# A change to a kernel

A Trainium2 kernel in Tile for eight cores. Each change is traced through the code before it is run; then its result is given, and at the end why.

## The inputs

From the reference program:

~~~python
D_MODEL = 2048
BATCH = 1
SEQ = 256
DEPTH = 2
HEAD_DIM = 128
BRANCH_HEADS = 4
BRANCH_WIDTH = BRANCH_HEADS * HEAD_DIM
N_BRANCH = 4
A_KV_HEADS = 2
A_HALF_WINDOW = 128
B_WIN_ROWS = 8
B_WIN_COLS = 16
C_PATTERNS = ((128, 1), (512, 4), (2048, 16))
C_GROUPS = len(C_PATTERNS)
C_KV_HEADS = BRANCH_HEADS
D_KV_HEADS = 2
GRID_W = 64
ROPE_THETA = 10000.0
Q_BLOCK = 128
NORM_EPS = 1e-6
F32 = jnp.float32
IN_SPLITS = (
    BRANCH_WIDTH, A_KV_HEADS * HEAD_DIM, A_KV_HEADS * HEAD_DIM, BRANCH_WIDTH,
    BRANCH_WIDTH, BRANCH_WIDTH, BRANCH_WIDTH, BRANCH_WIDTH,
    C_GROUPS * BRANCH_WIDTH, C_KV_HEADS * HEAD_DIM, C_KV_HEADS * HEAD_DIM, BRANCH_WIDTH,
    BRANCH_WIDTH, D_KV_HEADS * HEAD_DIM, D_KV_HEADS * HEAD_DIM, BRANCH_WIDTH,
    N_BRANCH * D_MODEL,
)
IN_WIDTH = sum(IN_SPLITS)
IN_OFFSETS = tuple(int(o) for o in np.cumsum(IN_SPLITS)[:-1])
kernel_name = 'hybrid_gated_four_mixer_encoder'
_drawn_inputs = setup_float32
def setup_float32(seed: int = 0) -> dict:
    key = jax.random.key(0)
    ks = jax.random.split(key, 11)
    nrm = jax.random.normal
    return {
        'x': nrm(ks[0], (BATCH, SEQ, D_MODEL), F32),
        'norm_g': 1.0 + 0.02 * nrm(ks[1], (DEPTH, D_MODEL), F32),
        'w_in': nrm(ks[2], (DEPTH, D_MODEL, IN_WIDTH), F32) * D_MODEL ** -0.5,
        'gate_b': 0.1 * nrm(ks[3], (DEPTH, N_BRANCH, D_MODEL), F32),
        'a_sink': 0.5 * nrm(ks[4], (DEPTH, BRANCH_HEADS), F32),
        'b_rpb': 0.1 * nrm(ks[5], (DEPTH, BRANCH_HEADS, 2 * B_WIN_ROWS - 1, 2 * B_WIN_COLS - 1), F32),
        'd_q_norm': 1.0 + 0.02 * nrm(ks[6], (DEPTH, HEAD_DIM), F32),
        'd_k_norm': 1.0 + 0.02 * nrm(ks[7], (DEPTH, HEAD_DIM), F32),
        'w_branch': nrm(ks[8], (DEPTH, N_BRANCH, BRANCH_WIDTH, D_MODEL), F32) * BRANCH_WIDTH ** -0.5,
        'w_out': nrm(ks[9], (DEPTH, D_MODEL, D_MODEL), F32) * D_MODEL ** -0.5,
        'final_norm_g': 1.0 + 0.02 * nrm(ks[10], (D_MODEL,), F32),
    }
def setup_float32(seed=0):
    import zlib
    import numpy as np
    out = dict(_drawn_inputs(seed))
    spreads = {}
    factors = {'norm_g': 8.0,
     'gate_b': 8.0,
     'a_sink': 8.0,
     'b_rpb': 6.749,
     'd_q_norm': 8.0,
     'd_k_norm': 8.0,
     'final_norm_g': 2.865}
    for name, (base, spread) in spreads.items():
        noise = np.random.default_rng([zlib.crc32(name.encode()), seed]).standard_normal(out[name].shape)
        drawn = base * np.exp(spread * noise) if base else spread * noise
        out[name] = __import__('jax').numpy.asarray(drawn.astype(out[name].dtype))
    for name, factor in factors.items():
        out[name] = (out[name] * factor).astype(out[name].dtype)
    return out
def setup_inputs():
    return {k: jnp.asarray(v).astype(jnp.bfloat16) for k, v in setup_float32(0).items()}
~~~

## The kernel

This version passes the check below. Parts that the changes do not touch are left out, as marked.

~~~python
import ml_dtypes
import numpy as np
import concourse.bass as bass
import concourse.tile as tile
from concourse import mybir
BF = mybir.dt.bfloat16
F16 = mybir.dt.float16
F32 = mybir.dt.float32
AF = mybir.ActivationFunctionType
ALU = mybir.AluOpType
AX = mybir.AxisListType
GROUP = [list(range(8))]
ALL = ("core_a", "core_b", "hbm")
SCALE = 128.0 ** -0.5
NEG = -1.0e30
ZMIN = -41.5
EPS = 1e-6
def input_shard_spec():
    return {
        "gate_b": (None, None, ALL),
        "w_branch": (None, None, None, ALL),
        "w_out": (None, None, ALL),
        "final_norm_g": (ALL,),
    }
# ... lines 25 to 77 left out
def kernel(tc, ins, outs):
    nc = tc.nc
    x, w_in = ins["x"], ins["w_in"]
    V, S, P, T, Q = nc.vector, nc.scalar, nc.gpsimd, nc.tensor, nc.sync
# ... lines 82 to 94 left out
    def pick(c_off, t2_off):
        return Q.snap(c_off * not2 + t2_off * is2)
    import contextlib
    with contextlib.ExitStack() as st:
        cst = st.enter_context(tc.sbuf_pool(name="cst", bufs=1))
        wpl = st.enter_context(tc.sbuf_pool(name="wpl", bufs=1))
        wk = st.enter_context(tc.sbuf_pool(name="wk", bufs=2))
        psp = st.enter_context(tc.psum_pool(name="psp", bufs=4))
        psa = st.enter_context(tc.psum_pool(name="psa", bufs=4))
        def pj(shape=(128, 256), dt=F32, name="pj"):
            t = psp.tile([128, 512], dt, name=name, tag="pj")
            return t[:, 0:256] if len(shape) == 2 else t[:].rearrange("p (a f) -> p a f", a=2)
        def pa(shape=(128, 512), dt=F32, name="pa"):
            return psa.tile(list(shape), dt, name=name, tag="pa")
        idb = cst.tile([128, 128], BF, name="idb")
        vg = cst.tile([16, 128], BF, name="vg")
        ones = cst.tile([128, 128], F32, name="ones")
        onesb = cst.tile([128, 128], BF, name="onesb")
        V.memset(onesb[:], 1.0)
        V.memset(ones[:], 1.0)
        vr = cst.tile([40, 128], BF, name="vr")
        xs = cst.tile([128, 2, 2048], BF, name="xs", tag="big8")
        xv = x[0].rearrange("(b p) d -> p b d", p=128)
        def load_x(eng, c):
            eng.dma_start(out=xs[:, :, c * 512:(c + 1) * 512], in_=xv[:, :, c * 512:(c + 1) * 512])
        load_x(Q, 0)
        S.dma_start(out=idb[:], in_=eye_d[:, :])
        S.dma_start(out=vg[:], in_=ins["norm_g"][0].rearrange("(k p) -> k p", p=128))
        for c in range(1, 4):
            load_x(S, c)
        W = {}
# ... lines 126 to 128 left out
        def pace(d):
            for other in ([loads[-3]] if len(loads) >= 3 else []) + ([gate_on[0]] if gate_on[0] is not None else []):
                tc.add_manual_dep(d.ins, other.ins.name,
                                  mybir.DependencyInfo(mybir.DependencyClass.Sync, mybir.DependencyReason.DATA),
                                  reason="pace")
            loads.append(d)
        def fetch(w, c, src, h, paced):
            d = Q.dma_start(out=w[:, h, :, c], in_=src.rearrange("(r e p) c -> e p r c", e=2, p=128)[h])
            if paced:
                pace(d)
            between[0]()
        def load_unit(l, key, off, paced=True):
            w = wpl.tile([128, 2, 8, 128], BF, name=f"w{key}{l}", tag="wu", bufs=6)
            for e in range(2):
                fetch(w, slice(0, 128), w_in[l, :, bass.ds(off, 128)], e, paced)
            W[l, key] = w
        def chunk(l, key, e):
            if (l, key) not in W:
                W[l, key] = wpl.tile([128, 2, 8, 128], BF, name=f"w{key}{l}", tag="wu", bufs=6)
            fetch(W[l, key], slice(0, 128), w_in[l, :, bass.ds(offs[key], 128)], e, True)
        def load_pair(l, key, off, paced=True):
            w = wpl.tile([128, 2, 8, 256], BF, name=f"w{key}{l}", tag="wp", bufs=6)
            for e in range(2):
                fetch(w, slice(0, 256), w_in[l, :, bass.ds(off, 256)], e, paced)
            W[l, key] = w
        def load_two(l, key, off0, off1, paced=True):
            w = wpl.tile([128, 2, 8, 256], BF, name=f"w{key}{l}", tag="wp", bufs=6)
            for i, o in enumerate((off0, off1)):
                for e in range(2):
                    fetch(w, slice(i * 128, (i + 1) * 128), w_in[l, :, bass.ds(o, 128)], e, paced)
            W[l, key] = w
        offs = {}
        offs["q0"] = pick(ctb, dd + p128 * 2)
        offs["k0"] = pick(ctb + 1536, dd + p128 + 512)
        offs["q1"] = pick(ctb + 512, dd + p128 * 2 + 128)
        offs["q2"] = pick(ctb + 1024, t128 + 1536)
        offs["k1"] = pick(t128 + 3072, t128 + 2048)
        offs["v0"] = pick(ctb + 2048, dd + p128 + 768)
        offs["v1"] = pick(Q.snap(((pid % 4) // 2) * 6656) + p128 * 2 + 1152, t128 + 2560)
# ... lines 168 to 170 left out
        def load_wb(l, paced=True):
            wb = wpl.tile([128, 16, 256], BF, name=f"wb{l}", tag="wp", bufs=6)
            wbv = ins["w_branch"][l].rearrange("n (m p) d -> p (n m) d", p=128)
            for e in range(2):
                d = Q.dma_start(out=wb[:, e * 8:e * 8 + 8], in_=wbv[:, e * 8:e * 8 + 8])
                if paced:
                    pace(d)
            W[l, "wb"] = wb
        def load_wo(l, paced=True):
            wo = wpl.tile([128, 2, 8, 256], BF, name=f"wo{l}", tag="wp", bufs=6)
            for e in range(2):
                fetch(wo, slice(0, 256), ins["w_out"][l], e, paced)
            W[l, "wo"] = wo
        for key in ("q0", "k0", "q1"):
            load_unit(0, key, offs[key], False)
        Q.dma_start(out=vr[0:16, :], in_=ins["gate_b"][:, :, :].rearrange("l n (b p) -> (l n b) p", p=128))
        Q.dma_start(out=vr[18:20, :], in_=ins["d_q_norm"][:, :])
        Q.dma_start(out=vr[20:22, :], in_=ins["d_k_norm"][:, :])
        Q.dma_start(out=vr[16:18, :], in_=ins["norm_g"][1, bass.ds(own, 256)].rearrange("(k p) -> k p", p=128))
        load_unit(0, "k1", offs["k1"], False)
        tab = cst.tile([128, 1032], F32, name="tab")
        Q.dma_start(out=tab[:], in_=tab_d[bass.ds(pid, 1)].rearrange("o p w -> (o p) w"))
        vc = cst.tile([128, 40], F32, name="vc")
        hh = [cst.tile([128, 8, 256], F16, name=f"hh{i}", tag=f"hh{i}") for i in range(2)]
        hl = [cst.tile([128, 8, 256], F16, name=f"hl{i}", tag=f"hl{i}") for i in range(2)]
        ssq = cst.tile([128, 2], F32, name="ssq")
        g0c = cst.tile([128, 16], F32, name="g0c")
        warm = pj(name="warm")
        xts = {}
        def x_transpose(c):
            xts[c] = [pa([128, 4, 256], BF, name="xta"), psp.tile([128, 4, 256], BF, name="xtb", tag="pj")]
            for xt in xts[c]:
                for kk in (0, 2, 1, 3):
                    for b in range(2):
                        T.transpose(xt[:, kk, b * 128:(b + 1) * 128], xs[:, b, (c * 4 + kk) * 128:(c * 4 + kk + 1) * 128], idb[:])
        def x_split(ks):
            for k in ks:
                xa, xb = xts[k // 4]
                S.activation(hh[k // 8][:, k % 8], xa[:, k % 4], AF.Copy, scale=g0c[:, k:k + 1])
                V.scalar_tensor_tensor(hl[k // 8][:, k % 8], xb[:, k % 4], g0c[:, k:k + 1], hh[k // 8][:, k % 8], ALU.mult, ALU.subtract)
        def x_squares():
            for b in range(2):
                jk = wk.tile([128, 2048], BF, name="jk", tag="ev20", bufs=1)
                S.activation(jk[:], xs[:, b], AF.Square, accum_out=ssq[:, b:b + 1])
        ones16 = cst.tile([128, 128], F16, name="ones16")
        idf = tab[:, 768:896]
        perm = [tab[:, 0:128], tab[:, 128:256]]
        idh = cst.tile([128, 128], F16, name="idh")
        idr = cst.tile([128, 128], BF, name="idr")
        perm16 = cst.tile([128, 2, 128], F16, name="perm16")
        id5 = cst.tile([128, 128], F32, name="id5")
        col = lambda c: tab[:, 896 + c:897 + c]
        gbh = cst.tile([128, 16], F32, name="gbh")
        g1s = cst.tile([128, 2], F32, name="g1s")
        nc32 = cst.tile([128, 1], F32, name="nc32")
        g2s = cst.tile([128, 2], F32, name="g2s")
        rope2 = cst.tile([128, 2, 256], F32, name="rope2")
        sink, m2, gqs, tq = [], [], [], {}
        msk = cst.tile([128, 3, 2, 256], BF, name="msk")
        rpb = ins["b_rpb"]
        bias = [cst.tile([128, 2, 4, 64], BF, name=f"br{l}") for l in range(2)]
        skr = cst.tile([128, 2, 2], BF, name="skr")
        xo = cst.tile([128, 2, 256], BF, name="xo")
        gfb = cst.tile([128, 256], BF, name="gfb")
        def load_bias(l, r):
            src = bass.AP(rpb.tensor if hasattr(rpb, "tensor") else rpb,
                          Q.snap((pid % 4) * 465 + (l * 1860 + (7 - r) * 31 + 15 - 63)),
                          [[1, 64], [31, 4], [1, 64]])
            Q.dma_start(out=bias[l][(r % 2) * 64:(r % 2) * 64 + 64, r // 2], in_=src)
        def load_sink():
            Q.dma_start(out=skr[:], in_=bass.AP(ins["a_sink"].tensor if hasattr(ins["a_sink"], "tensor") else ins["a_sink"],
                                                Q.snap((pid % 2) * 2), [[0, 128], [4, 2], [1, 2]]))
# ... lines 243 to 247 left out
        between[0] = lambda: small.pop(0)() if small else None
        load_unit(0, "q2", offs["q2"], False)
        load_two(0, "v", offs["v0"], offs["v1"], False)
        load_unit(0, "z", offs["z"], False)
        for n in range(4):
            load_pair(0, f"g{n}", offs["g", n], False)
        load_wb(0, False)
        load_wo(0, False)
        load_unit(1, "q0", offs["q0"], False)
        def rope_tables(l):
            gq, gp = gqs[l]
            eng = P if l else V
            tabs = cst.tile([128, 4, 256], F32, name=f"rt{l}", tag="rt")
            for a in range(2):
                eng.tensor_scalar(tabs[:, 2 * a], tab[:, 256:512], gq[:, a:a + 1], None, ALU.mult)
                eng.tensor_scalar(tabs[:, 2 * a + 1], tab[:, 512:768], gp[:, a:a + 1], None, ALU.mult)
            return tabs
        def setup_vectors():
            vT = pa([128, 40], BF, name="vT")
            T.transpose(vT[:, 16:38], vr[0:22, :], idb[0:22, 0:22])
            V.tensor_copy(out=vc[:, 16:38], in_=vT[:, 16:38])
            V.memset(ones16[:], 256.0)
            for l in range(2):
                gq = cst.tile([128, 2], F32, name=f"gq{l}")
                for a, r in enumerate((34 + l, 36 + l)):
                    V.tensor_scalar(gq[:, a:a + 1], vc[:, r:r + 1], col(3), col(4), ALU.mult, ALU.add)
                gqs.append(gq)
        def setup():
            V.tensor_copy(out=idh[:], in_=idf)
            V.tensor_copy(out=idr[:], in_=tab[:, 904:1032])
            V.tensor_copy(out=perm16[:], in_=tab[:, 0:256].rearrange("p (a q) -> p a q", a=2))
            P.tensor_scalar(id5[:], idf, 1.0 / 32, None, ALU.mult)
            P.tensor_scalar(gbh[:], vc[:, 16:32], -1.0, None, ALU.mult)
            P.tensor_scalar(g1s[:], vc[:, 32:34], 1.0 / 16, None, ALU.mult)
            for l in range(2):
                sk = cst.tile([128, 3, 2], F32, name=f"sk{l}")
                V.memset(sk[:], NEG)
                for s in range(2):
                    for b in range(2):
                        V.tensor_scalar(sk[:, s, b:b + 1], skr[:, l, s:s + 1], col(5), col(6), ALU.mult, ALU.add)
                nsk = cst.tile([128, 3, 2], F32, name=f"nsk{l}")
                V.tensor_scalar(nsk[:], sk[:], -1.0, None, ALU.mult)
                sink.append((sk, nsk))
                mb = cst.tile([128, 2, 256], BF, name=f"mb{l}")
# ... lines 292 to 295 left out
                gp_ps = pa([128, 2], name="gp")
                T.matmul(gp_ps[:], lhsT=perm[0], rhs=gq[:], start=True, stop=True)
                gp = cst.tile([128, 2], F32, name=f"gpp{l}")
                V.tensor_copy(out=gp[:], in_=gp_ps[:])
# ... lines 300 to 305 left out
        xoT = cst.tile([128, 2, 256], BF, name="xoT")
        xog = cst.tile([128, 2, 256], F32, name="xog", tag="jx")
        def residual():
            xo_ps = pa([128, 2, 256], BF, name="xops")
            for eb in range(2):
                for b in range(2):
                    T.transpose(xo_ps[:, eb, b * 128:(b + 1) * 128], xo[:, b, eb * 128:(eb + 1) * 128], idb[:])
            V.tensor_copy(out=xoT[:], in_=xo_ps[:])
            for eb in range(2):
                P.tensor_scalar(xog[:, eb], xoT[:, eb], g1s[:, eb:eb + 1], None, ALU.mult)
        def make_rstd(ss, scale, l):
            ms = wk.tile([128, 2], F32, name=f"ms{l}", tag="ms_", bufs=1)
            V.tensor_scalar(ms[:], ss, 1.0 / (2048 * scale), EPS / scale, ALU.mult, ALU.add)
            dg = wk.tile([128, 2, 128], F32, name=f"dg{l}", tag="dg_", bufs=1)
            for b in range(2):
                V.tensor_scalar(dg[:, b], idf, ms[:, b:b + 1], None, ALU.mult)
            rp = pa([128, 256], name="rp")
            T.matmul(rp[:], lhsT=ones[:], rhs=dg[:].rearrange("p b q -> p (b q)"), start=True, stop=True)
            R = wk.tile([128, 256], F32, name=f"R{l}", tag="R_", bufs=1)
            S.activation(R[:], rp[:], AF.Ln)
            S.activation(R[:], R[:], AF.Exp, scale=-0.5)
            Ri = wk.tile([128, 256], F32, name=f"Ri{l}", tag="R2_", bufs=1)
            V.tensor_scalar(Ri[:], rp[:], col(1), None, ALU.mult)
            rc = wk.tile([128, 2], F32, name=f"rc{l}", tag="rc_", bufs=1)
            S.activation(rc[:], ms[:], AF.Ln)
            S.activation(rc[:], rc[:], AF.Exp, scale=-0.5)
            return rc, R, Ri
        def gather(cc, i, ev, send, pat):
            inc = cc.remote_dma_broadcast_einops(ev, send, remote_sem=cc.sems[i], repeat=pat)
            return lambda: cc.wait_inc(cc.sems[i], inc, acquire=[ev])
        def layer(l, hT, hL, hB, rstd, xres, exchange, before=None):
            lo = hL is not None
            QD = F32 if l == 0 else F16
            UD = F32 if l == 0 else F16
            SD = F16 if l == 0 else BF
            one_ = ones16 if l == 0 else onesb
            order = [*range(0, 16, 2), *range(1, 16, 2)] if l == 0 else list(range(16))
            def part(ps, w, h, src, c0=0, lo=False):
                for k in order[8 * h:8 * h + 8]:
                    T.matmul(ps, lhsT=w[:, k % 2, k // 2, c0:c0 + 128], rhs=src(k), start=(k == order[0] and src is hT),
                             stop=(k == order[-1] and (src is hL or not lo)))
            def unit(ps, w, c0, lo=False):
                for h in range(2):
                    for src in ((hT, hL) if lo else (hT,)):
                        part(ps, w, h, src, c0, lo)
            def new():
                return pj([128, 256], name="u")
            def rope_a(ps, key, kind):
                U = wk.tile([128, 256], UD, name=f"U{key}", tag="U", bufs=3)
                S.activation(U[:], ps[:], AF.Copy)
                sq = None
                if kind < 2:
                    sq = wk.tile([128, 256], SD, name=f"sq{key}", tag="sq", bufs=2)
                    S.activation(sq[:], ps[:], AF.Square, scale=1.0 / 16 if l == 0 else 1.0)
                return U, sq
            def rope_b(us, key, kind, scale, other=None):
                U, sq = us
                _, R, Ri = rstd()
                pp = pa([128, 512], name="pp")
                sel = 0 if kind < 2 else 1
                if kind < 2:
                    T.matmul(pp[:, 256:512], lhsT=one_[:], rhs=sq[:], start=True, stop=True)
                T.matmul(pp[:, 0:256], lhsT=perm[sel] if l == 0 else perm16[:, sel], rhs=U[:], start=True, stop=True)
                if kind < 2:
                    ct, sn = tq[l][:, 2 * kind], tq[l][:, 2 * kind + 1]
                    rf = wk.tile([128, 256], F32, name=f"rf{key}", tag="rf", bufs=2)
                    V.scalar_tensor_tensor(rf[:], pp[:, 256:512], col(0), Ri[:], ALU.mult, ALU.add)
                    S.activation(rf[:], rf[:], AF.Ln)
                    S.activation(rf[:], rf[:], AF.Exp, scale=-0.5)
                else:
                    ct, sn = rope2[:, 0], rope2[:, 1]
                    rf = R
                t1 = wk.tile([128, 256], F32, name=f"t1{key}", tag="t1", bufs=2)
                t2 = wk.tile([128, 256], F32, name=f"t2{key}", tag="t2", bufs=2)
                P.tensor_tensor(out=t1[:], in0=U[:], in1=ct, op=ALU.mult)
                V.tensor_tensor(out=t2[:], in0=pp[:, 0:256], in1=sn, op=ALU.mult)
                V.tensor_tensor(out=t1[:], in0=t1[:], in1=t2[:], op=ALU.add)
                o = wk.tile([128, 256], QD, name=f"r{key}{l}", tag=f"r{key}", bufs=1)
                if other is None:
                    V.scalar_tensor_tensor(o[:], t1[:], scale, rf[:], ALU.mult, ALU.mult)
                else:
                    V.tensor_tensor(out=t1[:], in0=t1[:], in1=rf[:], op=ALU.mult)
                    V.scalar_tensor_tensor(o[:], t1[:], col(7), other[:], ALU.mult, ALU.add)
                return o
            nm = wk.tile([128, 3, 2], F32, name=f"nm{l}", bufs=1)
            ls = wk.tile([128, 3, 2], F32, name=f"ls{l}", bufs=1)
            Pm = wk.tile([128, 3, 2, 256], F16, name=f"P{l}", tag="P", bufs=1)
            def scores(j, q, k):
                sp = pa([128, 2, 256], name="sp")
                mk = msk[:, j] if j < 2 else m2[l][:]
                for b in range(2):
                    T.matmul(sp[:, b], lhsT=(idb if j < 2 else idr)[:], rhs=mk[:, b], start=True, stop=False)
                    T.matmul(sp[:, b], lhsT=q[:, b * 128:(b + 1) * 128], rhs=k[:], start=False, stop=True)
                V.tensor_reduce(nm[:, j], sp[:], AX.X, ALU.max, negate=True)
                V.tensor_tensor(out=nm[:, j], in0=nm[:, j], in1=sink[l][1][:, j], op=ALU.min)
                for b in range(2):
                    S.activation(Pm[:, j, b], sp[:, b], AF.Exp, bias=nm[:, j, b:b + 1], accum_out=ls[:, j, b:b + 1])
            zr = wk.tile([128, 3, 256], F32, name=f"zr{l}", tag="zr", bufs=1)
            tz = wk.tile([128, 3, 256], F32, name=f"tz{l}", tag="tz", bufs=1)
            def sigm(sl):
                S.activation(tz[:, sl], zr[:, sl], AF.Exp, scale=-1.0)
                S.activation(tz[:, sl], tz[:, sl], AF.Ln, bias=1.0)
                S.activation(tz[:, sl], tz[:, sl], AF.Exp, scale=-1.0)
            vv = wk.tile([128, 2, 2, 128], F16, name=f"vv{l}", tag="vv", bufs=1)
            fv = wk.tile([128, 2, 128], F16, name=f"fv{l}", tag="fv", bufs=1)
            def vproj(b):
                rc = rstd()[0]
                ps = new()
                for k in order:
                    T.matmul(ps[:], lhsT=hB(k, b), rhs=W[l, "v"][:, k % 2, k // 2], start=(k == order[0]), stop=(k == order[-1]))
                S.activation(vv[:, b], ps[:].rearrange("p (s d) -> p s d", s=2), AF.Copy, scale=rc[:, b:b + 1])
                V.tensor_scalar(zr[:, 1, b * 128:(b + 1) * 128], ps[:, 128:256], rc[:, b:b + 1], ZMIN, ALU.mult, ALU.max)
                P.tensor_scalar(fv[:, b], vv[:, b, 0], col(2), None, ALU.mult)
            tg = {}
            marks = {}
            def gate_mm(n, b=None, ps=None, dbs=(0, 1)):
                ps = pj([128, 2, 256], name="g") if ps is None else ps
                for db in dbs:
                    for k in order:
                        lw = W[l, f"g{n}"][:, k % 2, k // 2, db * 128:(db + 1) * 128]
                        out = ps[:, db] if b is None else ps[:, db, 0:128]
                        d_ = T.matmul(out, lhsT=lw, rhs=hT(k) if b is None else hB(k, b), start=(k == order[0]), stop=(k == order[-1]))
                        marks.setdefault((n, b, db), d_)
                return ps
            def gate_1(n, ps, b=None):
                w_, o_ = (256, 0) if b is None else (128, b * 128)
                gr = wk.tile([128, 2, 256], F32, name="gr", tag="gr", bufs=2)[:, :, 0:w_]
                V.tensor_tensor(out=gr, in0=ps[:, :, 0:w_], in1=rstd()[1][:, o_:o_ + w_].rearrange("p (o f) -> p o f", o=1).broadcast_to([128, 2, w_]), op=ALU.mult)
                for db in range(2):
                    c = l * 8 + n * 2 + db
                    S.activation(gr[:, db], gr[:, db], AF.Exp, scale=-1.0, bias=gbh[:, c:c + 1])
                return gr
            def gate_2(n, gr, b=None):
                V.tensor_scalar(gr, gr, 2.0 ** 60, None, ALU.min)
                S.activation(gr, gr, AF.Ln, bias=1.0)
                w_ = 256 if b is None else 128
                t_ = wk.tile([128, 2, w_], F32, name=f"tg{n}{b}", tag=f"tg{n}{b or 0}", bufs=1)
                S.activation(t_[:], gr, AF.Exp, scale=-1.0)
                tg[n, b] = t_
            PE_ = {mybir.EngineType.PE}
            with tc.manual_schedule(engines=PE_):
                if l == 0:
                    for i in range(20):
                        T.matmul(warm[:, 0:128], lhsT=onesb[:], rhs=onesb[:], start=True, stop=True)
                    gT = warm[:, 128:136].bitcast(BF)
                    T.transpose(gT, vg[:], idb[0:16, 0:16])
# ... lines 452 to 455 left out
                    x_split((0, 2, 4, 6, 1, 3, 8, 10))
                    def mms(ps, key, ks):
                        for k in ks:
                            for src in (hT, hL):
                                T.matmul(ps[:], lhsT=W[l, key][:, k % 2, k // 2], rhs=src(k), start=(k == 0 and src is hT), stop=(k == 15 and src is hL))
# ... lines 461 to 492 left out
                R = rstd()[1]
# ... lines 494 to 497 left out
                szx = wk.tile([128, 256], F32, name=f"szx{l}", tag="szx", bufs=1)
                P.tensor_tensor(out=szx[:], in0=zr[:, 2], in1=tz[:, 2], op=ALU.mult)
                P.tensor_scalar(szx[:], szx[:], col(2), None, ALU.mult)
                ck = wk.tile([128, 256], F32, name="ck", tag="ck", bufs=1)
# ... lines 502 to 515 left out
                szt = wk.tile([128, 2, 128], F16, name=f"szt{l}", tag="szt", bufs=1)
                P.tensor_tensor(out=szt[:].rearrange("p b d -> p (b d)"), in0=zr[:, 1], in1=tz[:, 1], op=ALU.mult)
                g0 = gate_mm(0)
                nM = wk.tile([128, 3, 2], F32, name=f"nM{l}", bufs=1)
                c1 = wk.tile([128, 2], F32, name=f"c1{l}", bufs=1)
                V.tensor_tensor(out=c1[:], in0=nm[:, 0], in1=nm[:, 1], op=ALU.min)
                V.tensor_tensor(out=c1[:], in0=c1[:], in1=nm[:, 2], op=ALU.min)
                e1 = wk.tile([128, 3, 2], F32, name=f"e1{l}", bufs=1)
                es = wk.tile([128, 3, 2], F32, name=f"es{l}", bufs=1)
# ... lines 525 to 528 left out
                tt = wk.tile([128, 3, 2], F32, name=f"tt{l}", bufs=1)
                V.tensor_tensor(out=tt[:], in0=e1[:], in1=ls[:], op=ALU.mult)
                ts = wk.tile([128, 2], F32, name=f"ts{l}", bufs=1)
                V.tensor_tensor(out=ts[:], in0=tt[:, 0], in1=tt[:, 1], op=ALU.add)
                V.tensor_tensor(out=ts[:], in0=ts[:], in1=tt[:, 2], op=ALU.add)
                LL = wk.tile([128, 3, 2], F32, name=f"LL{l}", bufs=1)
# ... lines 535 to 542 left out
                sz0 = wk.tile([128, 256], F32, name=f"sz0{l}", tag="sq", bufs=2)
# ... lines 544 to 550 left out
                szc = wk.tile([128, 256], F32, name=f"szc{l}", tag="szc", bufs=1)
                S.activation(szc[:], szT[:], AF.Copy, scale=col(2))
                pts = []
                for j in range(3):
                    D = wk.tile([128, 2, 128], F16, name=f"D{j}", tag=f"D{j}", bufs=1)
# ... lines 556 to 561 left out
                    s_ = wk.tile([128, 2, 256], F16, name=f"pts{j}", tag=f"pts{j}", bufs=1)
# ... lines 563 to 568 left out
                send1 = wk.tile([128, 3, 256], F16, name=f"send1{l}", tag="send1", bufs=1)
# ... lines 570 to 582 left out
            yzb = wk.tile([128, 4, 2, 256], F16, name=f"yzb{l}", tag="yzb", bufs=1)
            wb = W[l, "wb"]
            send2 = wk.tile([128, 2, 128], F16, name=f"send2{l}", tag="send2", bufs=1)
            send2h = [wk.tile([128, 128], F16, name=f"send2h{i}{l}", tag=f"send2h{i}", bufs=1) for i in range(2)]
            def yz(n, m, b):
                bs = slice(b * 128, (b + 1) * 128)
                if n == 2:
                    return ev1[:, m, 0, bs]
                if n == 1:
                    return yzb[:, m, 1, bs]
                r_ = (0 if n == 0 else 2) + m // 2
                return yzb[:, r_, 0, bs] if m % 2 else ev1[:, 4 + r_, 0, bs]
            def branch_mm(b):
                out = {}
                for n in (2, 0, 1, 3):
                    ps = (pa([128, 2, 256], name="br") if n in (2, 0) else pj([128, 2, 256], name="br"))[:, :, 0:128]
                    for db in range(2):
                        for m in range(4):
                            d_ = T.matmul(ps[:, db], lhsT=wb[:, n * 4 + m, db * 128:(db + 1) * 128], rhs=yz(n, m, b), start=(m == 0), stop=(m == 3))
                            marks.setdefault(("br", b, n), d_)
                    out[n] = ps
                return out
            def branch_mul(b, n, ps):
                gate = tg[3, b][:] if n == 3 else tg[n, None][:, :, b * 128:(b + 1) * 128]
                g_ = wk.tile([128, 2, 128], F16, name="gm", tag="gm", bufs=3)
                V.tensor_tensor(out=g_[:], in0=ps, in1=gate, op=ALU.mult)
                return g_
            def add(a, c, dst=None):
                dst = dst or wk.tile([128, 2, 128], F16, name="ga", tag="ga", bufs=2)
                V.tensor_tensor(out=dst[:], in0=a[:], in1=c[:], op=ALU.add)
                return dst
            def branch(b, g3):
                gr3 = gate_1(3, g3, b)
                ps = branch_mm(b)
                a = branch_mul(b, 2, ps[2])
                c = branch_mul(b, 0, ps[0])
                gate_2(3, gr3, b)
                a = add(a, c)
                a = add(a, branch_mul(b, 1, ps[1]))
                add(a, branch_mul(b, 3, ps[3]), send2)
            def branch_halves(g3):
                gr3 = gate_1(3, g3, 1)
                ps = {}
                for db in range(2):
                    for mk, ns in ((pa, (2, 0)), (pj, (1, 3))):
                        t_ = mk([128, 2, 256], name="bh")
                        for i_, n in enumerate(ns):
                            ps[db, n] = t_[:, i_, 0:128]
                            for m in range(4):
                                d_ = T.matmul(ps[db, n], lhsT=wb[:, n * 4 + m, db * 128:(db + 1) * 128], rhs=yz(n, m, 1), start=(m == 0), stop=(m == 3))
                                marks.setdefault(("br", 1, n), d_)
                def mul(db, n):
                    gate = tg[3, 1][:, db] if n == 3 else tg[n, None][:, db, 128:256]
                    g_ = wk.tile([128, 128], F16, name="gh", tag="gh", bufs=4)
                    V.tensor_tensor(out=g_[:], in0=ps[db, n], in1=gate, op=ALU.mult)
                    return g_
                def plus(a, c, dst=None):
                    dst = dst or wk.tile([128, 128], F16, name="gs", tag="gs", bufs=4)
                    V.tensor_tensor(out=dst[:], in0=a[:], in1=c[:], op=ALU.add)
                    return dst
                a0 = plus(mul(0, 2), mul(0, 0))
                gate_2(3, gr3, 1)
                c0, c1 = mul(0, 1), mul(1, 2)
                a0 = plus(a0, c0)
                c2, c0 = mul(1, 0), mul(0, 3)
                a1 = plus(c1, c2)
                plus(a0, c0, send2h[0])
                w0 = gather(cc, 2, ev2[1][:, :, 0], send2h[0][:], "R p f -> S p R f")
                c1, c2 = mul(1, 1), mul(1, 3)
                a1 = plus(a1, c1)
                plus(a1, c2, send2h[1])
                w1 = gather(cc, 3, ev2[1][:, :, 1], send2h[1][:], "R p f -> S p R f")
                return w0, w1
            with tc.manual_schedule(engines={mybir.EngineType.PE, mybir.EngineType.DVE}):
                gr1 = gate_1(1, g1)
# ... lines 658 to 660 left out
                gr2 = gate_1(2, g2)
                gate_2(2, gr2)
                gate_on[0] = marks[2, None, 1]
                if l == 1:
                    load_wo(1)
                else:
                    chunk(1, "k0", 0)
                    chunk(1, "k0", 1)
                    chunk(1, "q1", 0)
                for b, e in ((0, V), (1, P)):
                    bs = slice(b * 128, (b + 1) * 128)
                    e.tensor_tensor(out=yzb[:, :, :, bs], in0=ev1[:, 4:8, 1:3, bs], in1=ev1[:, 0:4, 1:3, bs], op=ALU.mult)
                branch(0, g3)
                wait_a = gather(cc, 1, ev2[0][:], send2[:], "R p a f -> S p R a f")
                waits = branch_halves(gate_mm(3, 1))
                if l == 0:
                    gate_on[0] = marks["br", 1, 0]
                    chunk(1, "q1", 1)
                wait_a()
                for w_ in waits:
                    w_()
            wo = W[l, "wo"]
            if l == 0:
                x1 = cst.tile([128, 2, 256], F32, name="x1")
                s3 = cst.tile([128, 2, 130], F32, name="s3")
                sp = pa([128, 2], name="ssp")
                sqx = [wk.tile([128, 2, 128], BF, name=f"sqx{b}", tag="sq", bufs=2) for b in range(2)]
                def project(b, pe, db):
                    for eb in range(2):
                        es_ = slice(eb * 128, (eb + 1) * 128)
                        for r in range(8):
                            d_ = T.matmul(pe[eb][:, 0:128], lhsT=wo[:, db, r, es_], rhs=ev2[b][:, r, db], start=(r == 0 and db == 0), stop=(r == 7 and db == 1))
                    return d_
                def message(b, pe):
                    for eb in range(2):
                        o_ = V.scalar_tensor_tensor(s3[:, b, eb * 64:(eb + 1) * 64].bitcast(F16), pe[eb][:, 0:128], g2s[:, eb:eb + 1], xog[:, eb, b * 128:(b + 1) * 128], ALU.mult, ALU.add)
                    return o_
                def residue(b, pe):
                    for eb in range(2):
                        bs = slice(b * 128, (b + 1) * 128)
                        V.scalar_tensor_tensor(x1[:, eb, bs], pe[eb][:, 0:128], 32.0, xres[:, eb, bs], ALU.mult, ALU.add)
                    S.activation(sqx[b][:], x1[:, :, b * 128:(b + 1) * 128], AF.Square)
                def squares(b):
                    for eb in range(2):
                        T.matmul(sp[:, b:b + 1], lhsT=sqx[b][:, eb], rhs=onesb[:, 0:1], start=(eb == 0), stop=(eb == 1))
                with tc.manual_schedule(engines={mybir.EngineType.PE}):
                    pe = [new(), new()]
                    project(0, pe, 0)
                    d_ = project(0, pe, 1)
                    gate_on[0] = d_
                    chunk(1, "k1", 0)
                    gate_on[0] = message(0, pe)
                    chunk(1, "k1", 1)
                    gather(cc, 4, evx[:, 0, :, 0:128], s3[:, 0, 0:128], "R p f -> S p R f")()
                    residue(0, pe)
                    pe = [new(), new()]
                    project(1, pe, 0)
                    squares(0)
                    project(1, pe, 1)
                    residue(1, pe)
                    message(1, pe)
                def after():
                    squares(1)
                    gate_on[0] = V.tensor_copy(out=s3[:, 1, 128:130], in_=sp[:])
                    chunk(1, "q2", 0)
                    chunk(1, "q2", 1)
                    load_two(1, "v", offs["v0"], offs["v1"])
                    load_unit(1, "z", offs["z"])
                    for n in range(4):
                        load_pair(1, f"g{n}", offs["g", n])
                    load_wb(1)
                    gather(cc, 5, evx[:, 1], s3[:, 1], "R p f -> S p R f")()
                return x1, evx, after
            waits = []
            sums = wk.tile([128, 2], F32, name="sums", tag="sums", bufs=1)
            for b, c0, n in ((0, 0, 256), (1, 0, 128), (1, 128, 128)):
                ps = new()[:, 0:n]
                for k in (*range(0, 16, 2), *range(1, 16, 2)):
                    T.matmul(ps, lhsT=ev2[b][:, k // 2, k % 2], rhs=wo[:, k % 2, k // 2, c0:c0 + n], start=(k == 0), stop=(k == 15), skip_group_check=True)
                    if k == 0:
                        for eb in range(n // 128):
                            T.matmul(ps[:, eb * 128:(eb + 1) * 128], lhsT=xres[:, c0 // 128 + eb, b * 128:(b + 1) * 128], rhs=id5[:], start=False, stop=False, skip_group_check=True)
                jq = wk.tile([128, n], F32, name=f"jq{n}", tag="t1", bufs=2)
                i_ = len(waits)
                sq_ = wk.tile([128, 1], F32, name=f"sq4{i_}", tag=f"sq4{i_}", bufs=1)
                S.activation(jq[:], ps, AF.Square, scale=32.0 * (2048 * 256) ** -0.5, accum_out=sq_[:])
                s4 = cst.tile([128, n // 2 + (c0 + n) // 256], F32, name=f"s4{i_}")
                V.scalar_tensor_tensor(s4[:].bitcast(F16)[:, 0:n], ps, 2.0, gfb[:, c0:c0 + n], ALU.mult, ALU.mult)
                if i_ == 0:
                    V.tensor_copy(out=s4[:, 128:129], in_=sq_[:])
                elif i_ == 1:
                    V.tensor_copy(out=sums[:, 0:1], in_=sq_[:])
                else:
                    V.tensor_tensor(out=s4[:, 64:65], in0=sums[:, 0:1], in1=sq_[:], op=ALU.add)
                waits.append(gather(cc, 4 + i_, evx[i_], s4[:], "R p f -> S p R f"))
            for w_ in waits:
                w_()
            return evx
        r0 = []
        def rstd0():
            if not r0:
                r0.append(make_rstd(ssq[:], 1.0, 0))
            return r0[0]
        def bufs12(l):
            return (wk.tile([128, 8, 3, 256], F16, name=f"ev1{l}", tag="ev1", bufs=1),
                    [wk.tile([128, 8, 2, 128], F16, name=f"ev2{b}{l}", tag=f"ev2{b}", bufs=1) for b in range(2)])
        def exchange(l, stack):
            ev1, ev2 = bufs12(l)
            if l == 0:
                evx = cst.tile([128, 2, 8, 130], F32, name="ev3", tag="big8")
                last = [evx[:]]
            else:
                e4 = [cst.tile([128, 1032], F32, name=f"ev4{b}", tag=f"hl{b}") for b in range(2)]
                evx = [t.rearrange("p (r f) -> p r f", r=8) for t in (e4[0][:], e4[1][:, 0:512], e4[1][:, 512:1032])]
                last = [e[:] for e in e4]
            cc = stack.enter_context(tc.collective(replica_groups=GROUP, shared_outs=[ev1[:], ev2[0][:], ev2[1][:], *last], sems=6 + l))
            return cc, ev1, ev2, evx
        cs0, cs1 = contextlib.ExitStack(), contextlib.ExitStack()
        x1, ev3, after = layer(0, lambda k: hh[k // 8][:, k % 8], lambda k: hl[k // 8][:, k % 8],
                               lambda k, b: hh[k // 8][:, k % 8, b * 128:(b + 1) * 128], rstd0, xoT, lambda: exchange(0, cs0))
        def before1():
            after()
            cs0.close()
        tq[1] = rope_tables(1)
        ev3h = ev3[:].bitcast(F16)
        r1 = []
        def rstd1():
            if not r1:
                ss1 = cst.tile([128, 2], F32, name="ss1")
                V.tensor_reduce(ss1[:], ev3[:, 1, :, 128:130].rearrange("p r b -> p b r"), AX.X, ALU.add)
                r1.append(make_rstd(ss1[:], 256.0, 1))
            return r1[0]
        ev4 = layer(1, lambda k: ev3h[:, :, k // 2, (k % 2) * 128:(k % 2) * 128 + 128], None,
                    lambda k, b: ev3h[:, b, k // 2, (k % 2) * 128:(k % 2) * 128 + 128], rstd1, x1, lambda: exchange(1, cs1), before1)
        cs1.close()
        ob = cst.tile([128, 2, 2048], BF, name="ob", tag="big8")
        epsf = cst.tile([128, 1], F32, name="epsf")
        V.memset(epsf[:], EPS / 256)
        ov = outs[0][0].rearrange("(b p) d -> p b d", p=128)
        for b in range(2):
            ss2 = wk.tile([128, 1], F32, name="ss2", tag="ss2", bufs=2)
            rcf = wk.tile([128, 1], F32, name="rcf", tag="rcf", bufs=2)
            parts = ((ev4[0], 0, 256),) if b == 0 else ((ev4[1], 0, 128), (ev4[2], 128, 128))
            e = parts[-1][0]
            V.tensor_reduce(ss2[:], e[:, :, e.shape[2] - 1:e.shape[2]].rearrange("p r o -> p o r"), AX.X, ALU.add)
            S.activation(rcf[:], ss2[:], AF.Ln, bias=epsf[:])
            S.activation(rcf[:], rcf[:], AF.Exp, scale=-0.5)
            obv = ob[:, b].rearrange("p (r f) -> p r f", f=256)
            for ra, rb, on_act in ((0, 2, 0), (2, 5, 1), (5, 8, 1)) if b else ((0, 4, 1), (4, 8, 1)):
                m = rb - on_act
                for e, c0, n in parts:
                    eh = e.bitcast(F16)
                    V.tensor_scalar(obv[:, ra:m, c0:c0 + n], eh[:, ra:m, 0:n], rcf[:], None, ALU.mult)
                    if on_act:
                        S.activation(obv[:, m, c0:c0 + n], eh[:, m, 0:n], AF.Copy, scale=rcf[:])
                Q.dma_start(out=ov[:, b, ra * 256:rb * 256], in_=ob[:, b, ra * 256:rb * 256])
~~~

## The check

Each version is built for the chip and then run in the instruction-level simulator with its race detector on. The run must end, and the outputs must be finite and agree with the reference within bounds. A version can fail by a data race, a semaphore race, a deadlock, NaN or inf, wrong values, a read of memory that it has not written, or a refusal by the build. The simulator fills memory that was never written with NaN and refuses most reads of bytes that still belong to an earlier tile. Tile gives a tile its slot at its first write; tiles of one tag take their slots in the order in which the code first writes them, while other ready work may be reordered; a deadlock over slots is found when the kernel is built. The race detector takes semaphore waits and drains, with what follows from them, as order. Queue order serves between TensorE's matmuls and transposes, except in the row-tile case below; on another engine it does not order a compute instruction's write after an earlier compute instruction's read, whatever the distance. It also counts as data races, when nothing orders them, two engines on one PSUM bank and 32-partition quadrant, reads included; two matmuls from different row tiles of one tiling mode into one bank and quadrant; and two Pool instructions in which different Q7 cores both read or both write the same 16 partitions, the cores being counted from each operand's start partition. A wait on an engine's compute instruction covers its earlier compute instructions. Most reads of SBUF or PSUM bytes last written under another tensor's name are refused, padding included.

## Change 1, to the kernel above

~~~diff
--- before.py
+++ after.py
@@ -207,7 +207,8 @@
             for k in ks:
                 xa, xb = xts[k // 4]
                 S.activation(hh[k // 8][:, k % 8], xa[:, k % 4], AF.Copy, scale=g0c[:, k:k + 1])
-                V.scalar_tensor_tensor(hl[k // 8][:, k % 8], xb[:, k % 4], g0c[:, k:k + 1], hh[k // 8][:, k % 8], ALU.mult, ALU.subtract)
+                eng, src = (P, xa) if k in (3, 7, 11) else (V, xb)
+                eng.scalar_tensor_tensor(hl[k // 8][:, k % 8], src[:, k % 4], g0c[:, k:k + 1], hh[k // 8][:, k % 8], ALU.mult, ALU.subtract)
         def x_squares():
             for b in range(2):
                 jk = wk.tile([128, 2048], BF, name="jk", tag="ev20", bufs=1)
@@ -667,6 +668,7 @@
                     chunk(1, "k0", 0)
                     chunk(1, "k0", 1)
                     chunk(1, "q1", 0)
+                    chunk(1, "q1", 1)
                 for b, e in ((0, V), (1, P)):
                     bs = slice(b * 128, (b + 1) * 128)
                     e.tensor_tensor(out=yzb[:, :, :, bs], in0=ev1[:, 4:8, 1:3, bs], in1=ev1[:, 0:4, 1:3, bs], op=ALU.mult)
@@ -675,7 +677,7 @@
                 waits = branch_halves(gate_mm(3, 1))
                 if l == 0:
                     gate_on[0] = marks["br", 1, 0]
-                    chunk(1, "q1", 1)
+                    chunk(1, "k1", 0)
                 wait_a()
                 for w_ in waits:
                     w_()
@@ -708,9 +710,9 @@
                     project(0, pe, 0)
                     d_ = project(0, pe, 1)
                     gate_on[0] = d_
-                    chunk(1, "k1", 0)
+                    chunk(1, "k1", 1)
                     gate_on[0] = message(0, pe)
-                    chunk(1, "k1", 1)
+                    chunk(1, "q2", 0)
                     gather(cc, 4, evx[:, 0, :, 0:128], s3[:, 0, 0:128], "R p f -> S p R f")()
                     residue(0, pe)
                     pe = [new(), new()]
@@ -722,7 +724,6 @@
                 def after():
                     squares(1)
                     gate_on[0] = V.tensor_copy(out=s3[:, 1, 128:130], in_=sp[:])
-                    chunk(1, "q2", 0)
                     chunk(1, "q2", 1)
                     load_two(1, "v", offs["v0"], offs["v1"])
                     load_unit(1, "z", offs["z"])
~~~

### Trace

1. The hunks in order.
   - `x_split`: for k in (3, 7, 11) the `scalar_tensor_tensor` that writes `hl` moves from `V` reading `xb` to `P` (GpSimd) reading `xa`. Both `xa` and `xb` come from `xts[c] = [pa([128, 4, 256], BF, name="xta"), psp.tile([128, 4, 256], BF, name="xtb", tag="pj")]`.
   - Gate section, l == 0: `chunk(1, "q1", 1)` is issued one place earlier, under `gate_on[0] = marks[2, None, 1]`.
   - After `branch_halves`: `chunk(1, "k1", 0)` replaces `chunk(1, "q1", 1)`.
   - Project section: `chunk(1, "k1", 1)` and `chunk(1, "q2", 0)` replace the two k1 chunks.
   - `after`: `chunk(1, "q2", 0)` is removed. Tag touched: "wu", 6 slots.

2. Which memory does the new Pool operand live in? `pa` returns `psa.tile(list(shape), dt, name=name, tag="pa")`, and `psa = st.enter_context(tc.psum_pool(name="psa", bufs=4))`. `xa` is therefore a PSUM tile, [128, 4, 256] bf16, 2048 bytes per partition, one bank. `T.transpose(xt[:, kk, ...], ...)` writes it, as TensorE output must.

3. Do the loops reach the Pool branch? The printed call `x_split((0, 2, 4, 6, 1, 3, 8, 10))` includes k = 3. Trip k = 0: `xts[0]`, `eng` is V and `src` is `xb`, as before. Trip k = 1 is the same. Trip k = 3: `xa, xb = xts[0]`, `(P, xa)` is chosen, and the call becomes `P.scalar_tensor_tensor(hl[0][:, 3], xa[:, 3], g0c[:, 3:4], hh[0][:, 3], ...)`. Trip k = 10, the last: V again. So the branch runs at least once, unconditionally, while the program is being built. Calls for 7 and 11 lie in omitted lines; k = 3 suffices.

4. Is that operand legal on Pool? `P` is bound by `V, S, P, T, Q = nc.vector, nc.scalar, nc.gpsimd, nc.tensor, nc.sync`, so the engine is GpSimd by explicit choice and nothing reroutes it. The Trainium skill's PSUM page states that GpSimd can neither read nor write PSUM, and that an op of that engine with a PSUM operand fails the compiler back end's verifier ("GPSIMD Instructions cannot access PSUM"). The input `xa[:, 3]` is exactly such an operand. The output `hl` and inputs `g0c` and `hh` are in SBUF (`cst`), which does not help. The passing kernel's printed Pool ops all take SBUF operands, among them `U`, `ct`, `zr`, `tz`, `szx`, `vv`, `xoT`, `ev1`. `residual`, for instance, copies `xo_ps` to `xoT` with V before P reads it. The refusal stands on the printed lines.

5. Could swapping `xb` for `xa` cause a bank conflict as well? Moving the reader off `xb` onto the bank that ScalarE reads in `S.activation(hh[...], xa[:, k % 4], ...)` puts two engines on one bank. For k = 3, however, the Pool op reads `hh[0][:, 3]`, which that activation writes, so it follows that activation. Another activation on the same `xa` tile, such as k = 2, comes earlier in program order, and Tile serializes same-bank accesses of two engines. No separate race is established. The values in `xa` and `xb` are equal, because both are filled with the same transposes.

6. Do the "wu" slots keep their order? Original order for layer 1: q0, k0 (0, 1), q1 (0), q1 (1), k1 (0, 1), q2 (0, 1), z. New order: k0, k0, q1, q1, k1, k1, q2, q2, z. Tiles are first written in the same order q0, k0, q1, k1, q2, z, so each takes the same predecessor slot. Layer 0 fills q0, k0, q1, k1, q2, z: six tiles in six slots. Layer 1's k1 then takes layer 0's k1 slot, and q2 takes q2's. Those unit projections precede the branches, since scores and `ev1` depend on them, so release does not wait on something later.

7. Does pacing form a cycle? k1 half 0 now depends on `marks["br", 1, 0]`, a matmul already issued. k1 half 1 depends on `d_`, and q2 half 0 on `message`, both earlier in the code. `loads[-3]` always names an earlier load. Each half is loaded once: k0 2, q1 2, k1 2, q2 2. No half is missing or repeated, so the weights are complete before layer 1 reads them.

8. The load hunks only shift transfers earlier and show no fault. The GpSimd read of a PSUM tile at k = 3 is certain on every schedule and is met before any simulation, when the instruction is built or verified. Forecast: the build refuses the kernel.

Verdict before the run: the build refuses it (chance of passing: 2 in 100).

### Result

The version was refused by the build.

~~~text
ValueError: I-311: Engine Pool is invalid for TensorScalarPtr instruction. Must be DVE. A scalar_tensor_tensor runs only on the Vector engine (DVE), and the compiler refuses the program. Use nc.vector.scalar_tensor_tensor
~~~

## Trying a fix

The message refuses `scalar_tensor_tensor` on Pool: it says that I-311, a TensorScalarPtr instruction, must be on DVE. The first hunk sets this off. In `x_split`, k = 3 of the printed call binds `eng` to `P`, and the next line issues the fused op there. Step 4 of the trace expected a refusal over the operand instead; that is a second fault on the same line, since `xa` comes from `psa`, a PSUM pool, which GpSimd cannot read. Changing only the opcode would leave it. A repair that keeps Pool in use has to read PSUM on V or S and give Pool an op it supports, on SBUF operands. V can scale `xb` into an fp32 tile, and P can subtract `hh` with `tensor_tensor`. The other printed `scalar_tensor_tensor` calls are all on V.

~~~diff
--- before.py
+++ after.py
@@ -208,6 +208,10 @@
                 xa, xb = xts[k // 4]
                 S.activation(hh[k // 8][:, k % 8], xa[:, k % 4], AF.Copy, scale=g0c[:, k:k + 1])
-                eng, src = (P, xa) if k in (3, 7, 11) else (V, xb)
-                eng.scalar_tensor_tensor(hl[k // 8][:, k % 8], src[:, k % 4], g0c[:, k:k + 1], hh[k // 8][:, k % 8], ALU.mult, ALU.subtract)
+                if k in (3, 7, 11):
+                    xg = wk.tile([128, 256], F32, name="xg", tag="t1", bufs=2)
+                    V.tensor_scalar(xg[:], xb[:, k % 4], g0c[:, k:k + 1], None, ALU.mult)
+                    P.tensor_tensor(out=hl[k // 8][:, k % 8], in0=xg[:], in1=hh[k // 8][:, k % 8], op=ALU.subtract)
+                else:
+                    V.scalar_tensor_tensor(hl[k // 8][:, k % 8], xb[:, k % 4], g0c[:, k:k + 1], hh[k // 8][:, k % 8], ALU.mult, ALU.subtract)
         def x_squares():
             for b in range(2):
~~~

Pool now gets a plain `tensor_tensor` with SBUF operands, a form the kernel already uses, and the product stays fp32 before the subtraction. The scratch shares tag "t1", whose two slots already hold 1024 bytes each, so it adds no space; each scratch tile is released by one Pool read that needs nothing later. V still reads `xb`, away from the bank of `xa`. The remaining risk is the shifted chunks, which had never run, though their order and slots look unchanged. Chance of passing: 88 in 100.

The patched version passed the check.

The pass confirms that the split form builds and that its values hold; the patched version was not run on a chip. The patch cures the fault. It gives up two parts of the hunk: Pool no longer does the multiply, and `xa` is no longer the source, so V still executes one instruction for each k in (3, 7, 11). The calls for 7 and 11 are in left-out lines; only k = 3 can be followed in the printed code. The shifted chunks are kept, but this run did not test them alone. No other printed place needs mending.

## Why change 1 failed

The deciding rule, that a `scalar_tensor_tensor` runs only on the Vector engine, comes from the message. Before the change every printed call of it went through `V`, which may also read PSUM, so the fused form was legal there. The operand's memory is a separate bar: the Trainium skill's PSUM page keeps GpSimd out of PSUM for reads and writes. The message names the engine and the instruction and no operand, so operands in SBUF alone would not have satisfied it.

On a chip. The build refuses this version, so no program exists and nothing reaches a chip.

The trace in hindsight. The refusal was forecast, and on the right call, but by another cause than the reported one. Step 3 showed that k = 3 builds a Pool `scalar_tensor_tensor`. Steps 4 and 8 then blamed the operand: "The GpSimd read of a PSUM tile at k = 3". No step asked whether GpSimd has that instruction.

The PSUM read is still illegal by the skill page, and the patched version does not have it. No run showed that refusal by itself.

The patched version keeps all the shifted loads and passes, so the run agrees with steps 6 and 7, which found no deadlock over the "wu" slots and no pacing cycle. The release order in step 6 rested partly on left-out lines.

To carry over. When a change moves an instruction to another engine, check first that the target engine has that instruction at all, then each operand's memory: here a `scalar_tensor_tensor` belongs to the Vector engine, and GpSimd cannot read PSUM either.
